# A change to a kernel

A Trainium2 kernel in Tile. Each change is traced through the code before it is run; then its result is given, and at the end why.

## The inputs

From the reference program:

~~~python
D_MODEL = 1024
BATCH = 1
SEQ = 256
DEPTH = 2
PLE_DIM = 256
N_BRANCHES = 3
POOL_WINDOWS = (2, 4, 8, 16)
POOL_GROUPS = 4
POOL_WIDTH = D_MODEL
POOL_GROUP_DIM = POOL_WIDTH // POOL_GROUPS
ATTN_GROUPS = ((128, 1), (512, 4), (2048, 16))
ATTN_HEADS_PER_GROUP = 4
ATTN_HEADS = ATTN_HEADS_PER_GROUP * len(ATTN_GROUPS)
ATTN_HEAD_DIM = 128
ATTN_WIDTH = ATTN_HEADS * ATTN_HEAD_DIM
ATTN_OUT_WIDTH = ATTN_HEADS_PER_GROUP * ATTN_HEAD_DIM
ALIBI_MAX_BIAS = 8.0
NEG_INF = -1e30
HGRN_HEADS = 8
HGRN_HEAD_DIM = 128
HGRN_WIDTH = HGRN_HEADS * HGRN_HEAD_DIM
HGRN_CHUNK = 32
FFN_HIDDEN = ((8 * D_MODEL + 3 * 256 - 1) // (3 * 256)) * 256
IN_SIZES = (POOL_WIDTH, ATTN_WIDTH, ATTN_WIDTH, ATTN_WIDTH,
            HGRN_WIDTH, HGRN_WIDTH, HGRN_WIDTH, HGRN_WIDTH, HGRN_WIDTH,
            N_BRANCHES * D_MODEL)
IN_WIDTH = sum(IN_SIZES)
DEEPNORM_ALPHA = (2 * DEPTH) ** 0.25
DEEPNORM_BETA = (8 * DEPTH) ** -0.25
LN_EPS = 1e-5
RMS_EPS = 1e-6
def setup_inputs(seed: int = 0) -> dict:
    key = jax.random.key(seed)
    ks = jax.random.split(key, 20)
    f32 = jnp.float32
    def dense(k, shape, fan_in, scale=1.0):
        return jax.random.normal(k, shape, f32) * (scale * fan_in ** -0.5)
    def gain(k, shape):
        return 1.0 + 0.02 * jax.random.normal(k, shape, f32)
    def small(k, shape):
        return 0.02 * jax.random.normal(k, shape, f32)
    return {
        "x": jax.random.normal(ks[0], (BATCH, SEQ, D_MODEL), f32),
        "p": jax.random.normal(ks[1], (DEPTH, BATCH, SEQ, PLE_DIM), f32),
        "w_in": dense(ks[2], (DEPTH, D_MODEL, IN_WIDTH), D_MODEL),
        "pool_w": dense(ks[3], (DEPTH, POOL_GROUPS, POOL_GROUP_DIM, POOL_GROUP_DIM), POOL_GROUP_DIM),
        "pool_scale": gain(ks[4], (DEPTH, POOL_WIDTH)),
        "w_branch_a": dense(ks[5], (DEPTH, POOL_WIDTH, D_MODEL), POOL_WIDTH),
        "w_branch_b": dense(ks[6], (DEPTH, ATTN_OUT_WIDTH, D_MODEL), ATTN_OUT_WIDTH),
        "w_branch_c": dense(ks[7], (DEPTH, HGRN_WIDTH, D_MODEL), HGRN_WIDTH),
        "hgrn_lb_logits": 0.5 * jax.random.normal(ks[8], (DEPTH, 2 * HGRN_WIDTH), f32),
        "hgrn_norm_w": gain(ks[9], (DEPTH, HGRN_WIDTH)),
        "w_out": dense(ks[10], (DEPTH, D_MODEL, D_MODEL), D_MODEL, DEEPNORM_BETA),
        "ln1_g": gain(ks[11], (DEPTH, D_MODEL)),
        "ln1_b": small(ks[12], (DEPTH, D_MODEL)),
        "w_ffn_gate": dense(ks[13], (DEPTH, D_MODEL, FFN_HIDDEN), D_MODEL),
        "w_ffn_up": dense(ks[14], (DEPTH, D_MODEL, FFN_HIDDEN), D_MODEL),
        "w_ffn_down": dense(ks[15], (DEPTH, FFN_HIDDEN, D_MODEL), FFN_HIDDEN, DEEPNORM_BETA),
        "w_ple_proj": dense(ks[16], (DEPTH, PLE_DIM, D_MODEL), PLE_DIM, DEEPNORM_BETA),
        "w_ple_gate": dense(ks[17], (DEPTH, D_MODEL, D_MODEL), D_MODEL),
        "ln2_g": gain(ks[18], (DEPTH, D_MODEL)),
        "ln2_b": small(ks[19], (DEPTH, D_MODEL)),
    }
def setup_inputs(seed=0):
    import zlib
    import numpy as np
    out = dict(_drawn_inputs(seed))
    spreads = {}
    factors = {'pool_scale': 8.0, 'hgrn_lb_logits': 8.0, 'hgrn_norm_w': 8.0}
    for name, (base, spread) in spreads.items():
        noise = np.random.default_rng([zlib.crc32(name.encode()), seed]).standard_normal(out[name].shape)
        drawn = base * np.exp(spread * noise) if base else spread * noise
        out[name] = __import__('jax').numpy.asarray(drawn.astype(out[name].dtype))
    for name, factor in factors.items():
        out[name] = (out[name] * factor).astype(out[name].dtype)
    return out
~~~

## The kernel

This version passes the check below. Parts that the changes do not touch are left out, as marked.

~~~python
from contextlib import ExitStack
import concourse.bass as bass
import concourse.tile as tile
from concourse import mybir
from concourse.masks import make_identity
from concourse._compat import with_exitstack
F32 = mybir.dt.float32
F32R = mybir.dt.float32r
I32 = mybir.dt.int32
AF = mybir.ActivationFunctionType
ALU = mybir.AluOpType
AX = mybir.AxisListType
P = 128
D = 1024
S = 256
KD = D // P
DEPTH = 2
ALPHA = (2 * DEPTH) ** 0.25
LN_EPS = 1e-5
RMS_EPS = 1e-6
FFN = 2816
NF = FFN // P
HEADS = 12
DH_SCALE = 128.0 ** -0.5
C_A, C_QA, C_KA, C_VA, C_QH, C_IH, C_FF, C_FB, C_GH, C_GATE = (
    0, 1024, 2560, 4096, 5632, 6656, 7680, 8704, 9728, 10752)
K_DIST = 0
K_MASK = K_DIST + 1024
K_TRIF = K_MASK + 544
K_TRIB = K_TRIF + 64
K_EDGE = K_TRIB + 64
K_END = K_EDGE + 4 * 16
def slope(h):
    return 2.0 ** (-8.0 * (h + 1) / HEADS)
# ... lines 35 to 63 left out
            c[:, K_EDGE + 16 * g + 8 + i] = w / (S - t + h)
    return c
@with_exitstack
def trunk(ctx: ExitStack, tc: tile.TileContext, x, p, w_in, pool_w, pool_scale, w_branch_a,
          w_branch_b, w_branch_c, hgrn_lb_logits, hgrn_norm_w, w_out, ln1_g, ln1_b, w_ffn_gate,
          w_ffn_up, w_ffn_down, w_ple_proj, w_ple_gate, ln2_g, ln2_b, consts, out):
    nc = tc.nc
    V, A, PE, G = nc.vector, nc.scalar, nc.tensor, nc.gpsimd
    ctx.enter_context(tc.manual_schedule(engines={
        mybir.EngineType.Activation, mybir.EngineType.DVE, mybir.EngineType.PE}))
    cst = ctx.enter_context(tc.tile_pool(name="cst", bufs=1))
    sl = ctx.enter_context(tc.tile_pool(name="sl", bufs=1))
    wp = ctx.enter_context(tc.tile_pool(name="wp", bufs=3))
    tp = ctx.enter_context(tc.tile_pool(name="tp", bufs=1))
    sm = ctx.enter_context(tc.tile_pool(name="sm", bufs=4))
    psg = ctx.enter_context(tc.tile_pool(name="psg", bufs=4, space=bass.MemoryType.PSUM))
    pst = ctx.enter_context(tc.tile_pool(name="pst", bufs=4, space=bass.MemoryType.PSUM))
    def slot(tag, shape, dt=F32):
        return sl.tile(shape, dt, tag=tag, name=tag)
    def work(shape, dt=F32):
        return tp.tile(shape, dt, tag="w", bufs=7, name="w")
    def misc(shape, dt=F32):
        return tp.tile(shape, dt, tag="m", bufs=4, name="m")
    def half2k(shape, dt=F32):
        return tp.tile(shape, dt, tag="h", bufs=10, name="h")
    def small(shape, tag):
        return sm.tile(shape, F32, tag=tag, name=tag)
    def gbank():
        return psg.tile([P, 512], F32, tag="g", name="g")
    def tbank():
        return pst.tile([P, 512], F32, tag="t", name="t")
    def f(ap):
        return ap.bitcast(F32)
    ident = cst.tile([P, P], F32, name="ident")
    make_identity(nc, ident)
    xt = slot("x", [P, 2, D])
    def load_x(t, hf):
        cs = slice(512 * hf, 512 * hf + 512)
        nc.sync.dma_start(out=xt[:, t, cs], in_=x[0, t * P:(t + 1) * P, cs])
    chunks = []
    def cols(w, c0):
        chunks.append((w[:, c0:c0 + 256].rearrange("(k p) c -> p k c", p=P), 8))
    def blk(w, r0, c0):
        chunks.append((w[r0:r0 + 512, c0:c0 + 512].rearrange("(k p) c -> p k c", p=P), 4))
    def rws(w, r0):
        chunks.append((w[r0:r0 + 256, :].rearrange("(k p) c -> p k c", p=P), 2))
    for l in range(DEPTH):
        def both(*c0s):
            for c0 in c0s:
                blk(w_in[l], 0, c0)
                blk(w_in[l], 512, c0)
# ... lines 115 to 130 left out
        for n in range(2):
            for k in range(2):
                blk(w_in[l], 512 * k, C_GATE + 1024 + 512 * n)
            blk(w_branch_b[l], 0, 512 * n)
        chunks.append((pool_w[l].rearrange("g (k p) c -> p (g k) c", p=P), 8))
        for n in range(2):
            for k in range(2):
# ... lines 138 to 151 left out
    NCH = len(chunks)
    raw, split = {}, {}
    pos = {"dma": 0, "split": 0, "use": 0}
    def dma_begin():
        i = pos["dma"]
        src, k = chunks[i]
        t = wp.tile([P, k, 2048 // k], F32, tag="raw", name="raw")
        raw[i] = t
        pos["dma"] += 1
        return k, lambda ks: nc.sync.dma_start(out=t[:, ks, :], in_=src[:, ks, :])
    def dma_chunk():
        if pos["dma"] < NCH:
            k, load = dma_begin()
            load(slice(0, k))
    def split_begin():
        i = pos["split"]
        k = chunks[i][1]
        t = raw.pop(i)
        hi = wp.tile([P, k, 2048 // k], F32R, tag="whi", name="whi")
        lo = wp.tile([P, k, 2048 // k], F32R, tag="wlo", name="wlo")
        split[i] = (hi, lo)
        pos["split"] += 1
        def hi_part(ks):
            A.activation(out=hi[:, ks, :], in_=t[:, ks, :], func=AF.Copy)
        def lo_part(ks):
            V.tensor_tensor(out=lo[:, ks, :], in0=t[:, ks, :], in1=f(hi[:, ks, :]), op=ALU.subtract)
            if ks.stop == k:
                dma_chunk()
        return k, hi_part, lo_part
    late = []
    def flush():
        if late:
            late.pop()()
    def split_chunk():
        flush()
        if pos["split"] < NCH:
            late.append(split_later())
    def split_later():
        k, hi_part, lo_part = split_begin()
        hi_part(slice(0, k))
        return lambda: lo_part(slice(0, k))
    def use_chunk():
        if pos["use"] == pos["split"] - 1:
            flush()
        i = pos["use"]
        pos["use"] += 1
        return split.pop(i)
    log = []
    tasks = []
    busy = []
    asleep = set()
    gated = set()
    credit = [0]
    live = [0]
    held = [0]
    scored = [0]
    def resume(t):
        try:
            c = next(t[1])
        except StopIteration:
            tasks.remove(t)
            return None
        if c is None:
            asleep.add(id(t))
        return c
    def amid(width=4):
        for t in tasks[:width]:
            if id(t) in asleep:
                asleep.discard(id(t))
                resume(t)
    def background(budget=3000, width=4):
        turn = 0
        credit[0] = min(credit[0] + budget, max(budget, 3000))
        while credit[0] > 0:
            act = [t for t in tasks[:width] if id(t) not in asleep]
            if not act:
                return
            t = act[turn % len(act)]
            turn += 1
            credit[0] -= resume(t) or 0
    def room(n):
        c = 0
        while held[0] + n > 10:
            amid()
            background(1000)
            c += 1
            assert c < 1000
        held[0] += n
        if c:
            log.append((pos["use"], "room", c))
    def banks_for(n):
        while live[0] + n > 4:
            yield None
        live[0] += n
    def free(n):
        live[0] -= n
    def finish(kind):
        n = 0
        while any(t[0] == kind for t in tasks):
            amid(8)
            background(10 ** 9, 8)
            n += 1
            assert n < 1000
        if n:
            log.append((pos["use"], kind, n))
    pend = []
    def step_end(then=None, budget=3000, banks=1, need=0):
        background(budget)
        if then is not None:
            pend.append((then, banks, need))
        while pend:
            fn, _, n = pend[0]
            if held[0] + n > 10 and sum(e[1] for e in pend) <= 2:
                break
            pend.pop(0)
            if n:
                room(n)
            fn()
        split_chunk()
    def mm3(ps, a, b, first, last):
        (ah, al), (bh, bl) = a, b
        PE.matmul(ps, lhsT=ah, rhs=bh, start=first, stop=False)
        PE.matmul(ps, lhsT=ah, rhs=bl, start=False, stop=False)
        PE.matmul(ps, lhsT=al, rhs=bh, start=False, stop=last)
    def gemm_cols(w, act, ps, nk=8, m0=0, nm=2):
        for m in range(nm):
            if m == 1:
                amid()
            for k in range(nk):
                ms = slice((m0 + m) * P, (m0 + m + 1) * P)
                mm3(ps[:, m * S:(m + 1) * S], (w[0][:, k, ms], w[1][:, k, ms]),
                    act(k), k == 0, k == nk - 1)
    def gemm_wide(w, ps):
        for m in range(2):
            ms = slice(m * P, (m + 1) * P)
            for k in range(KD):
                wide = (ps[m], w[0][:, k, ms], xx[:, k].rearrange("p a t -> p (a t)"))
                narrow = (ps[m][:, 0:S], w[1][:, k, ms], xx[:, k, 0, :])
                for i, (o, a, b) in enumerate((wide, narrow) if k == 0 else (narrow, wide)):
                    PE.matmul(o, lhsT=a, rhs=b, start=k == 0 and i == 0, stop=k == KD - 1 and i == 1,
                              skip_group_check=True)
    def joined(ps, dst):
        for m in range(2):
            A.activation(out=dst[:, m, :], in_=ps[m][:, 0:S], func=AF.Copy)
            V.tensor_tensor(out=dst[:, m, :], in0=dst[:, m, :], in1=ps[m][:, S:2 * S], op=ALU.add)
    def xk(k):
        return xh[:, k, :], xl[:, k, :]
    def xtok(k, t):
        return xh[:, k, t * P:(t + 1) * P], xl[:, k, t * P:(t + 1) * P]
    def xperm(k, t):
        return xh[:, k, t:S:2], xl[:, k, t:S:2]
    def tok_part(ps, w, i, n, act, t, passes=(0, 1, 2), ks=range(4)):
        if len(passes) == 3:
            order = [(k, p) for k in ks for p in passes]
        else:
            order = [(k, p) for p in passes for k in ks]
        for k, p in order:
            (ah, al), wh, wl = act(4 * i + k, t), w[0][:, k, :], w[1][:, k, :]
            a, b = ((ah, wh), (al, wh), (ah, wl))[p]
            PE.matmul(ps, lhsT=a, rhs=b, start=i == 0 and k == 0 and p == 0,
                      stop=i == n - 1 and k == 3 and p == 2)
    def tok_block(act, evac, n=2):
        ps = [gbank(), gbank()]
        for i in range(n):
            w = use_chunk()
            for t in range(2):
                tok_part(ps[t], w, i, n, act, t)
                if t == 0:
                    amid()
            step_end((lambda: [evac(t, ps[t]) for t in range(2)]) if i == n - 1 else None, banks=2)
    def split_to(hi, lo, src, scale=None):
        if scale is None:
            A.activation(out=hi, in_=src, func=AF.Copy)
            V.tensor_tensor(out=lo, in0=src, in1=f(hi), op=ALU.subtract)
        else:
            A.activation(out=hi, in_=src, func=AF.Copy, scale=scale)
            V.scalar_tensor_tensor(out=lo, in0=src, scalar=scale, in1=f(hi), op0=ALU.mult, op1=ALU.subtract)
    def newton(out, y, v, n):
        t = small([P, n], "rs_t")
        V.tensor_tensor(out=t, in0=y, in1=y, op=ALU.mult)
        V.tensor_tensor(out=t, in0=t, in1=v, op=ALU.mult)
        V.tensor_scalar(out=t, in0=t, scalar1=-0.5, scalar2=1.5, op0=ALU.mult, op1=ALU.add)
        V.tensor_tensor(out=out, in0=t, in1=y, op=ALU.mult)
    def rsqrt(out, v, n):
        y = small([P, n], "rs_y")
        G.tensor_tensor(out=y, in0=v, in1=mhalf.to_broadcast([P, n]) if n > 1 else mhalf, op=ALU.pow)
        newton(out, y, v, n)
    def turn_x(t, hf):
        ps = tbank()
        for k in range(4):
            PE.transpose(ps[:, k * P:(k + 1) * P], xt[:, t, (4 * hf + k) * P:(4 * hf + k + 1) * P], ident)
        return ps
    def split_x(t, hf, ps, hi=True, lo=True):
        v = ps.rearrange("p (k t) -> p k t", t=P)
        ks, ts_ = slice(4 * hf, 4 * hf + 4), slice(t * P, (t + 1) * P)
        if hi:
            A.activation(out=xh[:, ks, ts_], in_=v, func=AF.Copy)
        if lo:
            V.tensor_tensor(out=xl[:, ks, ts_], in0=v, in1=f(xh[:, ks, ts_]), op=ALU.subtract)
    def transpose_x(t, hf):
        split_x(t, hf, turn_x(t, hf))
    class Norm:
        def __init__(self, t, gb, scale):
            self.t, self.gb, self.scale = t, gb, scale
            self.st = small([P, 2, 6], "ln_st")
        def add(self, hf, ps):
            dst = xt[:, self.t, 512 * hf:512 * hf + 512]
            if self.scale is None:
                V.tensor_tensor(out=dst, in0=dst, in1=ps, op=ALU.add)
            else:
                V.scalar_tensor_tensor(out=dst, in0=dst, scalar=self.scale, in1=ps, op0=ALU.mult, op1=ALU.add)
            V.bn_stats(out=self.st[:, hf, :], in_=dst)
        def rest(self, then=None):
# ... lines 365 to 370 left out
            G.tensor_tensor(out=y, in0=ve, in1=mhalf, op=ALU.pow)
            cs = [slice(512 * hf, 512 * hf + 512) for hf in range(2)]
            for c in cs:
                V.scalar_tensor_tensor(out=xt[:, t, c], in0=xt[:, t, c], scalar=mv[:, 0:1], in1=gb[:, 0, c],
                                       op0=ALU.subtract, op1=ALU.mult)
            r = small([P, 1], "ln_r")
            newton(r, y, ve, 1)
            for hf, c in enumerate(cs):
                V.scalar_tensor_tensor(out=xt[:, t, c], in0=xt[:, t, c], scalar=r, in1=gb[:, 1, c],
                                       op0=ALU.mult, op1=ALU.add)
                if then is not None:
                    then(t, hf)
    def load_gb(tag, g, b):
        t = slot(tag, [P, 2, D])
        nc.scalar.dma_start(out=t[:, 0, :], in_=g[None, :].to_broadcast([P, D]))
        nc.scalar.dma_start(out=t[:, 1, :], in_=b[None, :].to_broadcast([P, D]))
        return t
    def hgrn_task(l, hp, q, ff, kf, fb, kb, vt, gt, oh, ol):
        F, B = attF, attB
        while busy:
            yield None
        busy.append(hp)
        dg, across = None, []
        smask = kc[:, K_MASK:K_MASK + 512]
        emask = kc[:, K_MASK + 1:K_MASK + 513]
        def c32(a):
            return a.rearrange("p (h b c u) -> p (h b) c u", h=2, c=2, u=32)
        def c4(a):
            return a.rearrange("p (h b c u) -> p h b c u", h=2, c=2, u=32)
        for d in range(2):
            fwd = d == 0
            e, la = (0, 1) if fwd else (1, 0)
            ft, kt = (ff, kf) if fwd else (fb, kb)
            f0 = ft[:, 1:513]
            Ct, Rt = work([P, 512]), work([P, 512])
            if fwd:
                V.tensor_tensor_scan(out=Ct, data0=smask, data1=f0, initial=0.0, op0=ALU.max, op1=ALU.mult)
                yield 1200
                V.tensor_tensor_scan(out=Rt[:, ::-1], data0=ft[:, 2:514][:, ::-1], data1=emask[:, ::-1],
                                     initial=0.0, op0=ALU.mult, op1=ALU.max)
            else:
                V.tensor_tensor_scan(out=Ct[:, ::-1], data0=emask[:, ::-1], data1=f0[:, ::-1],
                                     initial=0.0, op0=ALU.max, op1=ALU.mult)
                yield 1200
# ... lines 415 to 417 left out
            QI, KI = work([P, 512]), work([P, 512])
            C, R, q3, k3, q2, k2 = c32(Ct), c32(Rt), c32(q), c32(kt), c32(QI), c32(KI)
            V.reciprocal(out=q2[:, :, e, :], in_=R[:, :, e, :])
            yield 1730
# ... lines 422 to 432 left out
            QL = work([P, 2, 5, 64])
            KL = None
            qb = range(1, 4) if fwd else range(0, 3)
            kb_ = range(0, 3) if fwd else range(1, 4)
            for L, blks, src, intra, own, far, fac in (
                    (QL, qb, q, QI, e, la, Ct), (KL, kb_, kt, KI, la, e, Rt)):
                if L is None:
                    L = KL = work([P, 2, 5, 64])
                b0 = blks[0]
                dst = L[:, :, 0:5:2, :].rearrange("p h b (c u) -> p h b c u", u=32)
                def v(a):
                    return c4(a)[:, :, b0:b0 + 3]
                V.tensor_tensor(out=dst[:, :, :, own, :], in0=v(src)[:, :, :, own, :],
                                in1=v(fac)[:, :, :, own, :], op=ALU.mult)
                V.tensor_tensor(out=dst[:, :, :, far, :], in0=v(intra)[:, :, :, far, :],
                                in1=tot[:, :, b0:b0 + 3, own, :].to_broadcast([P, 2, 3, 32]), op=ALU.mult)
                yield 600
            t64 = small([P, 2, 4, 1], "t64")
            V.tensor_tensor(out=t64, in0=tot[:, :, :, 0, :], in1=tot[:, :, :, 1, :], op=ALU.mult)
            for L, lo_side, sc in ((QL, not fwd, 2 if fwd else 1), (KL, fwd, 1 if fwd else 2)):
                s_pos, d_pos = (0, 1) if lo_side else (4, 3)
                V.tensor_tensor(out=L[:, :, d_pos, :], in0=L[:, :, s_pos, :],
                                in1=t64[:, :, sc, :].to_broadcast([P, 2, 64]), op=ALU.mult)
            held[0] -= 5 * d
            yield 650
            yield None
            if dg is None:
                yield from banks_for(1)
                dg = tbank()
            else:
                yield from banks_for(2)
            for h in range(2):
                for b in range(4):
                    cs = slice(h * S + 64 * b, h * S + 64 * b + 64)
                    po, co = 64 * (b % 2), d * S + (2 * h + b // 2) * 64
                    PE.matmul(dg[po:po + 64, co:co + 64], lhsT=KI[:, cs], rhs=QI[:, cs], start=True, stop=True)
            across.append((QL, KL))
            if d == 0:
                continue
            cr, lg = tbank(), tbank()
            for h in range(2):
                for t in range(2):
                    co = (2 * h + t) * 64
                    for po, (Q, K) in zip((0, 64), across):
                        PE.matmul(cr[po:po + 64, co:co + 64], lhsT=K[:, h, 4 * t, :], rhs=Q[:, h, 4 * t, :],
                                  start=True, stop=True)
            for h in range(2):
                for e, (Q, K) in enumerate(across):
                    qp = Q[:, h, 2:4, :] if e == 0 else Q[:, h, 1:3, :]
                    kp = K[:, h, 1:3, :] if e == 0 else K[:, h, 2:4, :]
                    co = (2 * h + e) * P
                    PE.matmul(lg[:, co:co + P], lhsT=kp.rearrange("p b u -> p (b u)"),
                              rhs=qp.rearrange("p b u -> p (b u)"), start=True, stop=True)
            if d == 1:
                busy.clear()
        for d, t, k in ((0, F, K_TRIF), (1, B, K_TRIB)):
            V.copy_predicated(out=t, mask=kc[:, k:k + 64].bitcast(I32)[:, None, :].to_broadcast([P, 4, 64]),
                              data=dg[:, d * S:(d + 1) * S].rearrange("p (g c) -> p g c", c=64))
            yield 330
        at = misc([P, 4, P])
        al = misc([P, 4, P])
        for hf in range(2):
            r = slice(64 * hf, 64 * hf + 64)
            A.activation(out=at[r, :, 64 * (1 - hf):64 * (1 - hf) + 64],
                         in_=cr[r, 0:256].rearrange("p (g c) -> p g c", c=64), func=AF.Copy)
            V.tensor_tensor(out=at[r, :, 64 * hf:64 * hf + 64], in0=F[r], in1=B[r], op=ALU.add)
        A.activation(out=al, in_=lg.rearrange("p (g c) -> p g c", c=P), func=AF.Copy)
        free(3)
        yield 850
        yield None
        while l not in gated:
            yield None
        yield from banks_for(1)
        po = tbank()
        for t in range(2):
            for h in range(2):
                hs = slice((2 * hp + h) * P, (2 * hp + h + 1) * P)
                o = po[:, (2 * t + h) * P:(2 * t + h + 1) * P]
                PE.matmul(o, lhsT=at[:, 2 * h + t, :], rhs=vt[:, t, hs], start=True, stop=False)
                PE.matmul(o, lhsT=al[:, 2 * h + 1 - t, :], rhs=vt[:, 1 - t, hs], start=False, stop=True)
        ms = small([P, 4], "ms")
        sq = misc([P, 512])
        for i in range(4):
            A.activation(out=sq[:, i * P:(i + 1) * P], in_=po[:, i * P:(i + 1) * P], func=AF.Square,
                         accum_out=ms[:, i:i + 1])
        V.tensor_scalar(out=ms, in0=ms, scalar1=1.0 / P, scalar2=RMS_EPS, op0=ALU.mult, op1=ALU.add)
        r = small([P, 4], "rms")
        y = small([P, 4], "rs_y")
        G.tensor_tensor(out=y, in0=ms, in1=mhalf.to_broadcast([P, 4]), op=ALU.pow)
        yield 300
        newton(r, y, ms, 4)
        yield 600
        for t in range(2):
            for h in range(2):
                hs = slice((2 * hp + h) * P, (2 * hp + h + 1) * P)
                i = 2 * t + h
                V.scalar_tensor_tensor(out=gt[:, t, hs], in0=po[:, i * P:(i + 1) * P], scalar=r[:, i:i + 1],
                                       in1=gt[:, t, hs], op0=ALU.mult, op1=ALU.mult)
            yield 800
        free(1)
        yield None
        yield from banks_for(1)
        pt = tbank()
        for h in range(2):
            hs = slice((2 * hp + h) * P, (2 * hp + h + 1) * P)
            for t in range(2):
                PE.transpose(pt[:, h * S + t * P:h * S + (t + 1) * P], gt[:, t, hs], ident)
        for h in range(2):
            k = 2 * hp + h
            nw = vec[:, 16 + 8 * l + k:17 + 8 * l + k]
            split_to(oh[:, k, :], ol[:, k, :], pt[:, h * S:(h + 1) * S], nw)
            if h == 1:
                free(1)
            yield 400
    def attn_task(j, qs, ks, va, vb, ob):
        hh = j % 2
        sj = slope(j)
        js = slice(j * P, (j + 1) * P)
        yield None
        yield from banks_for(2)
        pss = []
        for t in range(2):
            ts_ = slice(hh * S + t * P, hh * S + (t + 1) * P)
            ps = tbank()
            PE.matmul(ps[:, 0:256], lhsT=qs[0][:, ts_], rhs=ks[0][:, hh * S:(hh + 1) * S], start=True, stop=True)
            PE.matmul(ps[:, 256:384], lhsT=qs[1][:, ts_], rhs=ks[1][:, ts_], start=True, stop=True)
            PE.matmul(ps[:, 384:512], lhsT=qs[2][:, ts_], rhs=ks[2][:, ts_], start=True, stop=True)
            pss.append(ps)
        scored[0] += 1
        if scored[0] % 2 == 0:
            held[0] -= 6
        parts = []
        for t, ps in enumerate(pss):
            sc = misc([P, 512])
            mx = small([P, 1], "mx")
            V.tensor_tensor_reduce(out=sc, in0=ps, in1=kc[:, K_DIST + 512 * t:K_DIST + 512 * t + 512],
                                   scale=sj, scalar=-3.0e38, op0=ALU.subtract, op1=ALU.max, accum_out=mx)
            nm = small([P, 1], "nm")
            V.tensor_scalar(out=nm, in0=mx, scalar1=-1.0, scalar2=None, op0=ALU.mult)
            den = small([P, 1], "den")
            A.activation(out=sc, in_=sc, func=AF.Exp, bias=nm, accum_out=den)
            free(1)
            parts.append((sc, den))
            yield 900
        for sc, den in parts:
            rd = small([P, 1], "rd")
            V.reciprocal(out=rd, in_=den)
            V.tensor_scalar(out=sc, in0=sc, scalar1=rd, scalar2=None, op0=ALU.mult)
            yield 500
        pts = []
        for sc, den in parts:
            yield None
            yield from banks_for(1)
            pp = tbank()
            for i in range(4):
                PE.transpose(pp[:, i * P:(i + 1) * P], sc[:, i * P:(i + 1) * P], ident)
            pt = misc([P, 512])
            A.activation(out=pt, in_=pp, func=AF.Copy)
            free(1)
            pts.append(pt)
        yield None
        yield from banks_for(1)
        po = tbank()
        for t, pt in enumerate(pts):
            o = po[:, t * P:(t + 1) * P]
            PE.matmul(o, lhsT=va[:, 0, js], rhs=pt[:, 0:P], start=True, stop=False)
            PE.matmul(o, lhsT=va[:, 1, js], rhs=pt[:, P:2 * P], start=False, stop=False)
            PE.matmul(o, lhsT=va[:, t, 512 + j * P:512 + (j + 1) * P], rhs=pt[:, 2 * P:3 * P], start=False, stop=False)
            PE.matmul(o, lhsT=vb[:, t, js], rhs=pt[:, 3 * P:4 * P], start=False, stop=True)
        src = po[:, 0:S].rearrange("p (r i) -> p r i", r=2)
        def nat(a):
            return a.rearrange("p (i r) -> p r i", r=2)
        split_to(nat(ob[:, 0, j, :]), nat(ob[:, 1, j, :]), src)
        free(1)
        yield 400
    def pool_task(l, g, a, mix):
        while busy or scored[0] < 4 * l + 4:
            yield None
        busy.append(g)
        w = 2 << g
        h = w // 2
        cur = a
        lo = 0
        n = 272
        for s in range(g + 1):
            nxt = work([P, 2, 272])
            sh = 1 if s == 0 else 1 << (s - 1)
            l2 = lo + sh
            r2 = n if s == 0 else n - sh
            right = 0 if s == 0 else sh
            V.tensor_tensor(out=nxt[:, :, l2:r2], in0=cur[:, :, l2 - sh:r2 - sh],
# ... lines 624 to 635 left out
        yield 850
        while held[0] + 2 > 10:
            yield None
        held[0] += 2
# ... lines 640 to 647 left out
    _, load0 = dma_begin()
# ... lines 649 to 654 left out
    _, load1 = dma_begin()
# ... lines 656 to 660 left out
    kc = cst.tile([P, K_END], F32, name="kc")
    vec = cst.tile([P, 64], F32, name="vec")
    lb = cst.tile([P, 16], F32, name="lb")
    omlb = cst.tile([P, 16], F32, name="omlb")
    mhalf = cst.tile([P, 1], F32, name="mhalf")
    attF = cst.tile([P, 4, 64], F32, name="attF")
    attB = cst.tile([P, 4, 64], F32, name="attB")
    def load_constants():
        nc.sync.dma_start(out=kc, in_=consts)
        rows = tp.tile([64, P], F32, tag="h", bufs=10, name="rows")
        for i, src in enumerate((pool_scale, hgrn_norm_w)):
            nc.sync.dma_start(out=rows[16 * i:16 * i + 16, :], in_=src.rearrange("l (k p) -> (l k) p", p=P))
        nc.sync.dma_start(out=rows[32:64, :], in_=hgrn_lb_logits.rearrange("l (k p) -> (l k) p", p=P))
        psc = tbank()
        PE.transpose(psc[:, 0:64], rows, ident[0:64, 0:64])
        V.tensor_copy(out=vec, in_=psc[:, 0:64])
        lbm = cst.tile([P, 16], F32, name="lbm")
        lbe = cst.tile([P, 2, 16], F32, name="lbe")
        lbd = cst.tile([P, 16], F32, name="lbd")
        V.memset(mhalf, -0.5)
        V.tensor_tensor(out=lbm, in0=vec[:, 32:48], in1=vec[:, 48:64], op=ALU.max)
        for l in range(2):
            V.tensor_tensor(out=lbe[:, l, :], in0=vec[:, 32 + 16 * l:48 + 16 * l], in1=lbm, op=ALU.subtract)
        A.activation(out=lbe, in_=lbe, func=AF.Exp)
        V.tensor_tensor(out=lbd, in0=lbe[:, 0, :], in1=lbe[:, 1, :], op=ALU.add)
        V.reciprocal(out=lbd, in_=lbd)
# ... lines 687 to 693 left out
    for l in range(DEPTH):
        vt = slot("s4", [P, 2, D])
        gt = slot("s5", [P, 2, D])
        def ev(hf, t, ps):
            A.activation(out=vt[:, t, 512 * hf:512 * hf + 512], in_=ps, func=AF.Copy)
        if l == 0:
            still = work([P, 512])
            V.memset(still, 0.0)
            def spin(n):
                for _ in range(n):
                    PE.matmul(idle[:, 0:S], lhsT=still[:, 0:P], rhs=still[:, 0:S], start=True, stop=True)
            idle = tbank()
            spin(3)
            ps = [gbank(), gbank()]
# ... lines 708 to 711 left out
            def piece(k):
                hi_part(slice(k, k + 1))
                lo_part(slice(k, k + 1))
# ... lines 715 to 743 left out
        else:
            ws = [use_chunk() for _ in range(3)]
            ps = [[gbank(), gbank()] for _ in range(2)]
            def go(t, hf, i, passes=(0, 1, 2)):
                tok_part(ps[t][hf], ws[2 * hf + i], i, 2, xtok, t, passes)
# ... lines 749 to 767 left out
            split_chunk()
            ws.append(use_chunk())
            for t in range(2):
                go(t, 1, 1)
# ... lines 772 to 776 left out
        for hp in range(4):
# ... lines 778 to 780 left out
            def ev_q(ps=ps_q, five=five):
                q = half2k([P, 512])
                A.activation(out=q, in_=ps, func=AF.Sigmoid)
                V.tensor_tensor(out=q, in0=q, in1=ps, op=ALU.mult)
                five.append(q)
            step_end(ev_q, need=1)
            for d in range(2):
                ps = gbank()
                gemm_cols(use_chunk(), xk, ps)
                def ev_f(ps=ps, d=d, hp=hp, five=five):
                    ft, kt = half2k([P, 514]), half2k([P, 512])
                    A.activation(out=ft[:, 1:513], in_=ps, func=AF.Sigmoid)
                    V.tensor_scalar(out=ft[:, 0:514:513], in0=ft[:, 1:513:511], scalar1=1.0, scalar2=1.0,
                                    op0=ALU.max, op1=ALU.min)
                    A.activation(out=kt, in_=ps, func=AF.Sigmoid, scale=-1.0)
                    if l > 0:
                        for h in range(2):
# ... lines 798 to 803 left out
                    if d == 1:
                        tasks.append(("hgrn", hgrn_task(l, hp, *five, vt, gt, oh, ol)))
                step_end(ev_f, need=2)
            if hp == 0:
                for hf in range(2):
                    def ev(t, ps, hf=hf):
                        s = misc([P, 512])
                        A.activation(out=s, in_=ps, func=AF.Sigmoid)
                        V.tensor_tensor(out=gt[:, t, 512 * hf:512 * hf + 512], in0=ps, in1=s, op=ALU.mult)
                        if hf == 1 and t == 1:
                            gated.add(l)
                    tok_block(xtok, ev)
            for g in {1: (0, 1), 3: (2,)}.get(hp, ()):
                def ev(t, ps, g=g):
                    dst = va[:, t, 512 * g:512 * g + 512] if g < 2 else vb[:, t, :]
                    A.activation(out=dst, in_=ps, func=AF.Copy)
                tok_block(xperm, ev)
        ob = slot("s8", [P, 2, 4, S], F32R)
        for jp in range(2):
            qk = []
            for i in range(6):
                ps = gbank()
                gemm_cols(use_chunk(), xk, ps)
                def ev_qk(ps=ps, jp=jp, i=i, qk=qk):
                    t = half2k([P, 512])
                    for h in range(2):
                        A.activation(out=t[:, h * S:(h + 1) * S].rearrange("p (r i) -> p r i", r=2),
                                     in_=ps[:, h * S:(h + 1) * S].rearrange("p (i r) -> p r i", r=2),
                                     func=AF.Copy, scale=DH_SCALE / slope(2 * jp + h) if i < 3 else 1.0)
                    qk.append(t)
                    if i == 5:
                        for h in range(2):
                            tasks.append((f"attn{jp}", attn_task(2 * jp + h, qk[0:3], qk[3:6], va, vb, ob)))
                step_end(ev_qk, 3300, need=1)
        mix = {}
        for g in range(4):
            ps = gbank()
            gemm_cols(use_chunk(), xk, ps)
            def ev_a(ps=ps, g=g):
                a = half2k([P, 2, 272])
                A.activation(out=a[:, :, 8:264], in_=ps.rearrange("p (m t) -> p m t", t=S), func=AF.Copy)
                for c0 in (0, 264):
                    V.tensor_scalar(out=a[:, :, c0:c0 + 8], in0=a[:, :, 8:16], scalar1=0.0, scalar2=0.0,
                                    op0=ALU.max, op1=ALU.min)
                tasks.append(("pool", pool_task(l, g, a, mix)))
            step_end(ev_a, need=1)
        finish("hgrn")
        mg = slot("s4", [P, 2, D])
        def gate(ps, s):
            A.activation(out=s, in_=ps, func=AF.Tanh, scale=0.5)
            return s
        def branch(n, gates, act, first=False, pieces=2, then=None):
            def ev_gate(t, ps):
                gate(ps, gates[:, t, :])
            def ev(t, ps):
                s, dst = gates[:, t, :], mg[:, t, 512 * n:512 * n + 512]
                if first:
                    V.scalar_tensor_tensor(out=dst, in0=s, scalar=1.0, in1=ps, op0=ALU.add, op1=ALU.mult)
                else:
                    V.scalar_tensor_tensor(out=s, in0=s, scalar=1.0, in1=ps, op0=ALU.add, op1=ALU.mult)
                    V.tensor_tensor(out=dst, in0=dst, in1=s, op=ALU.add)
            tok_block(xtok, ev_gate)
            tok_block(act, ev, n=pieces)
        def tok_of(hi, lo):
            return lambda k, t: (hi(k)[:, t * P:(t + 1) * P], lo(k)[:, t * P:(t + 1) * P])
        for n in range(2):
            branch(n, slot("s5", [P, 2, 512]), tok_of(lambda k: oh[:, k, :], lambda k: ol[:, k, :]), first=True)
        finish("attn1")
        for n in range(2):
# ... lines 873 to 878 left out
        for g in range(4):
            ps = tbank()
            mh, ml = mix[g]
            for m in range(2):
# ... lines 883 to 893 left out
        def turn(n):
            for j in (2 * n, 2 * n + 1):
                ps = tbank()
                for k in range(2):
                    for t in range(2):
                        c0 = (2 * j + k) * P
                        PE.transpose(ps[:, k * S + t * P:k * S + (t + 1) * P], mg[:, t, c0:c0 + P], ident)
                ks = slice(2 * j, 2 * j + 2)
                v = ps.rearrange("p (k t) -> p k t", t=S)
                A.activation(out=mh[:, ks, :], in_=v, func=AF.Copy, scale=0.5)
                V.scalar_tensor_tensor(out=ml[:, ks, :], in0=v, scalar=0.5, in1=f(mh[:, ks, :]),
                                       op0=ALU.mult, op1=ALU.subtract)
        def turn_later(n):
            yield None
            turn(n)
            yield 1300
        for n in range(2):
            branch(n, slot("s8", [P, 2, 512]), tok_of(lambda k: ph[:, k, :], lambda k: pl_[:, k, :]))
            if n == 0:
                tasks.append(("turn", turn_later(0)))
        tpp = slot("s8", [P, 2, 2, S], F32R)
        tph, tpl = tpp[:, 0], tpp[:, 1]
        ps = tbank()
        for k in range(2):
            for t in range(2):
                PE.transpose(ps[:, k * S + t * P:k * S + (t + 1) * P], pT[:, t, k * P:(k + 1) * P], ident)
        split_to(tph.rearrange("p k t -> p (k t)"), tpl.rearrange("p k t -> p (k t)"), ps)
        gb = load_gb("s5", ln1_g[l], ln1_b[l])
        def rows_gemm(n, act, norms, between=None):
            banks = [[gbank(), gbank()], [gbank(), gbank()]]
            def part(i, w, t, hf, ks=(0, 1)):
                cs = slice(512 * hf, 512 * hf + 512)
                for k in ks:
                    mm3(banks[t][hf], act(2 * i + k, t), (w[0][:, k, cs], w[1][:, k, cs]),
                        i == 0 and k == 0, i == n - 1 and k == 1)
            for i in range(n - 2):
                w = use_chunk()
                for t in range(2):
                    for hf in range(2):
                        part(i, w, t, hf)
                if i == 0 and between is not None:
                    between()
                step_end()
# ... lines 937 to 945 left out
        class Handover:
# ... lines 947 to 959 left out
            def finish(self):
                self.ps = [turn_x(1, hf) for hf in range(2)]
                for hf in range(2):
                    split_x(1, hf, self.ps[hf], lo=False)
            def finish_lo(self):
                for hf in range(2):
                    split_x(1, hf, self.ps[hf], hi=False)
        finish("turn")
        norms = [Norm(t, gb, ALPHA) for t in range(2)]
# ... lines 969 to 972 left out
        for t in range(2):
            for hf in range(2):
                ps = gbank()
                cs = slice(512 * hf, 512 * hf + 512)
                for k in range(2):
                    tk = slice(t * P, (t + 1) * P)
                    mm3(ps, (tph[:, k, tk], tpl[:, k, tk]), (w[0][:, k, cs], w[1][:, k, cs]), k == 0, k == 1)
                A.activation(out=pl2[:, t, cs], in_=ps, func=AF.Copy, scale=0.5)
        def ev(hf, t, ps):
            cs = slice(512 * hf, 512 * hf + 512)
            s = gate(ps, misc([P, 512]))
            V.scalar_tensor_tensor(out=s, in0=s, scalar=1.0, in1=pl2[:, t, cs], op0=ALU.add, op1=ALU.mult)
            V.scalar_tensor_tensor(out=xt[:, t, cs], in0=xt[:, t, cs], scalar=ALPHA, in1=s,
                                   op0=ALU.mult, op1=ALU.add)
        ws = [use_chunk(), use_chunk()]
        ps = [gbank(), gbank()]
        def go(t, i, passes=(0, 1, 2)):
            tok_part(ps[t], ws[i], i, 2, xtok, t, passes)
# ... lines 991 to 1007 left out
        hs = [slot(tag, [P, 2, 4, S], F32R) for tag in ("sa", "sb", "s4", "s5", "s8")]
        hs.append(slot("s7", [P, 2, 2, S], F32R))
        for c in range(NF // 2):
            pg, pu = [gbank(), gbank()], [tbank(), tbank()]
            gemm_wide(use_chunk(), pg)
            s, u = misc([P, 2, S]), misc([P, 2, S])
            def ev_g():
                joined(pg, s)
                A.activation(out=s, in_=s, func=AF.Silu)
            def ev_u():
                joined(pu, u)
                V.tensor_tensor(out=s, in0=s, in1=u, op=ALU.mult)
                i = 2 * (c % 2)
                split_to(hs[c // 2][:, 0, i:i + 2, :], hs[c // 2][:, 1, i:i + 2, :], s)
# ... lines 1022 to 1028 left out
        def store(t, hf):
            cs = slice(512 * hf, 512 * hf + 512)
            nc.sync.dma_start(out=out[0, t * P:(t + 1) * P, cs], in_=xt[:, t, cs])
        def hact(k, t):
            a = hs[k // 4]
            tk = slice(t * P, (t + 1) * P)
            return a[:, 0, k % 4, tk], a[:, 1, k % 4, tk]
        norms = [Norm(t, gb, None) for t in range(2)]
        if not last:
            norm1 = Handover(norms, *rows_gemm(NF // 2, hact, norms))
        else:
# ... lines 1040 to 1046 left out
_INS = ['x', 'p', 'w_in', 'pool_w', 'pool_scale', 'w_branch_a', 'w_branch_b', 'w_branch_c',
        'hgrn_lb_logits', 'hgrn_norm_w', 'w_out', 'ln1_g', 'ln1_b', 'w_ffn_gate', 'w_ffn_up',
        'w_ffn_down', 'w_ple_proj', 'w_ple_gate', 'ln2_g', 'ln2_b']
_OUTS = [((1, S, D), 'float32')]
def kernel(**inputs):
    import numpy as _np
    import concourse.bacc as _bacc
    import concourse.tile as _tile
    from concourse import mybir as _mybir
    from concourse.bass_utils import run_bass_kernel_spmd as _run
    nc = _bacc.Bacc("TRN2", target_bir_lowering=False, num_devices=1)
    arrays, args = {}, []
    given = {name: inputs[name] for name in _INS}
    given["consts"] = constants()
    for name, a in given.items():
        a = _np.ascontiguousarray(a)
        arrays[f"in_{name}_dram"] = a
        args.append(nc.dram_tensor(f"in_{name}_dram", a.shape, _mybir.dt.from_np(a.dtype), kind="ExternalInput").ap())
    for i, (shape, dtype) in enumerate(_OUTS):
        dt = _mybir.dt.from_np(_np.dtype(dtype))
        args.append(nc.dram_tensor(f"out_{i}_dram", shape, dt, kind="ExternalOutput").ap())
    with _tile.TileContext(nc) as tc:
        trunk(tc, *args)
    r = _run(nc, [arrays], core_ids=[0])
    got = tuple(r.results[0][f"out_{i}_dram"] for i in range(len(_OUTS)))
    return got[0]
~~~

## The check

Each version is built for the chip and then run in the instruction-level simulator with its race detector on. The run must end, and the outputs must be finite and agree with the reference within bounds. A version can fail by a data race, a semaphore race, a deadlock, NaN or inf, wrong values, a read of memory that it has not written, or a refusal by the build. The simulator fills memory that was never written with NaN and refuses most reads of bytes that still belong to an earlier tile. Tile gives a tile its slot at its first write; tiles of one tag take their slots in the order in which the code first writes them, while other ready work may be reordered; a deadlock over slots is found when the kernel is built.

## Change 1, to the kernel above

~~~diff
--- before.py
+++ after.py
@@ -200,6 +200,7 @@
     tasks = []
     busy = []
     asleep = set()
+    queued = []
     gated = set()
     credit = [0]
     live = [0]
@@ -215,6 +216,8 @@
             asleep.add(id(t))
         return c
     def amid(width=4):
+        while queued and live[0] < 4:
+            queued.pop(0)()
         for t in tasks[:width]:
             if id(t) in asleep:
                 asleep.discard(id(t))
@@ -390,7 +393,7 @@
         while busy:
             yield None
         busy.append(hp)
-        dg, across = None, []
+        dgs, across = [], []
         smask = kc[:, K_MASK:K_MASK + 512]
         emask = kc[:, K_MASK + 1:K_MASK + 513]
         def c32(a):
@@ -455,17 +458,24 @@
                                 in1=t64[:, :, sc, :].to_broadcast([P, 2, 64]), op=ALU.mult)
             held[0] -= 5 * d
             yield 650
-            yield None
-            if dg is None:
-                yield from banks_for(1)
-                dg = tbank()
+            def diagonal(d=d, KI=KI, QI=QI):
+                if d == 0:
+                    live[0] += 1
+                    dgs.append(tbank())
+                for h in range(2):
+                    for b in range(4):
+                        cs = slice(h * S + 64 * b, h * S + 64 * b + 64)
+                        po, co = 64 * (b % 2), d * S + (2 * h + b // 2) * 64
+                        PE.matmul(dgs[0][po:po + 64, co:co + 64], lhsT=KI[:, cs], rhs=QI[:, cs],
+                                  start=True, stop=True)
+            if d == 0:
+                queued.append(diagonal)
             else:
+                yield None
+                while not dgs:
+                    yield None
                 yield from banks_for(2)
-            for h in range(2):
-                for b in range(4):
-                    cs = slice(h * S + 64 * b, h * S + 64 * b + 64)
-                    po, co = 64 * (b % 2), d * S + (2 * h + b // 2) * 64
-                    PE.matmul(dg[po:po + 64, co:co + 64], lhsT=KI[:, cs], rhs=QI[:, cs], start=True, stop=True)
+                diagonal()
             across.append((QL, KL))
             if d == 0:
                 continue
@@ -485,6 +495,7 @@
                               rhs=qp.rearrange("p b u -> p (b u)"), start=True, stop=True)
             if d == 1:
                 busy.clear()
+        dg = dgs[0]
         for d, t, k in ((0, F, K_TRIF), (1, B, K_TRIB)):
             V.copy_predicated(out=t, mask=kc[:, k:k + 64].bitcast(I32)[:, None, :].to_broadcast([P, 4, 64]),
                               data=dg[:, d * S:(d + 1) * S].rearrange("p (g c) -> p g c", c=64))
~~~

### Trace

1. Hunks in order.
   - `queued = []`: a new Python list of closures.
   - `amid`: pops closures while `live[0] < 4`, ahead of resuming sleeping tasks.
   - `hgrn_task` head: `dg` becomes the list `dgs`, one per generator.
   - Diagonal block: the 8 matmuls per direction move into `diagonal(d, KI, QI)`. Direction 0 queues it and takes one "t" bank when it runs. Direction 1 sleeps, waits for `dgs`, takes two banks and calls it. The "w" tiles `QI`, `KI` of direction 0 are now read at a later place in the code.
   - `dg = dgs[0]` before `copy_predicated`.

2. Does the closure bind the right tiles? `def diagonal(d=d, KI=KI, QI=QI)` fixes all three at definition, so direction 1's rebinding cannot reach it. `h`, `b`, `cs`, `po`, `co` are its own locals. `dgs` belongs to one generator call and is never rebound. For d = 0, h = 1, b = 3: `cs` = 448:512, `po` = 64, `co` = 0 + (2+1)*64 = 192. For d = 1 the columns start at 256. These are the removed block's regions, with the same operands. Closed by the default arguments.

3. Is bank counting preserved? Removed: `yield from banks_for(1)` and `dg = tbank()`. Added: the test `live[0] < 4` in `amid`, then `live[0] += 1` and `dgs.append(tbank())`. One bank is admitted only when at most three are live. Direction 1 adds two through `banks_for(2)`; `diagonal()` with d = 1 adds none; `cr, lg` follow. Then `free(3)`. The sum is 1 + 2 - 3 = 0.

4. Can `dgs[0]` be indexed while empty? Direction 1 has `while not dgs: yield None` ahead of `diagonal()`, and `dg = dgs[0]` comes after both directions. Each sleep is ended by an `amid`, which pops the queue before it resumes the task. Two closures queued at once would need two tasks in their directions together; `while busy` admits one until `busy.clear()`, which follows direction 1's matmuls. Closed by `while not dgs`; `busy` only keeps two closures from being queued at once.

5. Can the builder's Python loop spin for ever on a queued closure? That needs `live[0]` to stay at 4 with no holder progressing. A scored attention task holding banks runs to its `free(1)` lines without needing another bank. A previous `hgrn_task` holding three reaches `free(3)` after yields with costs only. When it holds `po` it likewise frees it without new banks. Holders therefore drain.

6. The main change is in the "w" slots, `bufs=7`. Direction 0 writes Ct, Rt, QI, KI, QL, KL: six tiles. QL and KL live until the cross matmuls of direction 1; QI and KI live until the direction-0 diagonal. Ct and Rt are last seen as `fac` on the Vector engine. Direction 1 then wants Ct', Rt', QI' (4 + 3 = 7 slots, they fit) and KI' (an eighth). KI' therefore waits for the queued diagonal to release QI or KI. Previously the sleep put that diagonal in the code ahead of Ct'; now Ct', Rt', QI' can precede it, which fits, and KI' could precede it too. Lines 415 to 417 and 422 to 432 are left out, so any further tile there cannot be counted.

7. Can KI' be written in the code ahead of the diagonal in ordinary steps? The diagonal is queued in the resume that yields 1200. The backward branch's second scan follows, with its cost unseen. Then comes `V.reciprocal(out=q2...)` with `yield 1730`, and KI' can be written only afterwards, if `q2` is the first of the pair as printed. Credit is at most 3000, or 3300 in the q/k steps: 3300 - 1200 - 1730 = 370. A second scan of the same length priced like the first makes it negative, so the background call ends before KI'. The next background call is preceded by `amid`: `gemm_cols` calls it at `m == 1`, `tok_block` at `t == 0`, `room` before `background(1000)`. So the diagonal is emitted first whenever `live[0] < 4` there.

8. Is `live[0]` 4 at such an `amid`? An attention task takes 2 and, in the same resume, runs the first score tile through `free(1)` before `yield 900`. Two of them leave 2 live, or 3 beside a previous head pair's `po`. The three banks of a previous head pair go back after two yields of 330, while the new pair must first go through direction 0 with costs of thousands. A full house exactly at this point looks unlikely on the printed costs, though the attention order is dynamic.

9. If KI' did get ahead, would the engines lock? The Vector queue would stand at KI' until PE runs the diagonal. PE would have to reach it past GEMMs emitted between, which need `lo_part` subtractions and evacuations that might sit behind KI' on the Vector engine. The kernel's `tc.manual_schedule` lists PE, so PE could not skip those GEMMs. That is the real deadlock route, open only if an `amid` is missed or skipped.

10. `finish("hgrn")` is the one place with unlimited credit: `background(10 ** 9, 8)` can carry a task from direction 0 through KI' without an `amid`. Nothing but tasks runs there, and tasks emit PE work only after sleeping, so the next `amid` emits the diagonal with no GEMM between. KI' then waits on a PE instruction whose predecessors on PE were emitted before KI' and depend only on earlier work. Its bank would have to be free without a reader behind KI'. By rough count the head pairs cost about 20 thousand each, and about 31 steps of 3000 or more follow the first one, so the last pair should be past direction 0 here. No cycle shows.

11. Do the lost waits expose a race? Tile traces PE's reads of QI and KI, so the slot release still follows the diagonal, and the bank's reader `copy_predicated` follows both directions' matmuls. Running the closure in `amid` disturbs no accumulation group: at `m == 1`, m = 0's group is complete; in `tok_block` a group can be open, but the groups are in separate banks. It writes a "t" bank, never the "g" bank in use. Clearing written-bits with `start=True` inside `dg` leaves data alone, as the skill's PSUM page states, and nothing there accumulates.

12. Neighbours and other tag users: `pool_task` also takes "w" tiles, but waits on `busy`, which stays set from before direction 0 until PE's last read of these tiles is emitted. `held[0] -= 5 * d` still precedes the sleep, and no half-size tile is read by the diagonal.

13. Weighing: values, banks and regions are unchanged. The riskiest new access is PE's late read of direction 0's `KI`/`QI` against the first write of KI' with seven slots. It is held by the 1200 and 1730 yields and by the `amid` ahead of each background call. The remaining fault would be a slot deadlock if some `amid` finds four live banks or the unseen lines hold another tile. The forecast is a pass.

Verdict before the run: it passes the check (chance of passing: 73 in 100).

### Result

The version deadlocked.

~~~text
DeadlockException: Deadlock detected!
Tile m_2741 (needed by I-2743, InstCustomDveAnt from kernel.py::579) is waiting for a slot of tag 'm' (without tag= or offset=, a tile's tag is its name) of pool 'tp' (bufs=4); all of that tag's slots are held by m_2649, m_2656, m_2724, m_2731.
Tile raw_2815 (needed by I-2816, InstDMACopy from kernel.py::161) is waiting for a slot of tag 'raw' (without tag= or offset=, a tile's tag is its name) of pool 'wp' (bufs=3); all of that tag's slots are held by raw_2538, raw_2607, raw_2689.
Tile t_2845 (needed by I-2846, InstMatmult from kernel.py::609) is waiting for a slot of tag 't' (without tag= or offset=, a tile's tag is its name) of pool 'pst' (bufs=4); all of that tag's slots are held by t_2733, t_2737, t_2748, t_2752.
If the tiles on a line above must be live at the same time, raise bufs= for their tag or give some of them another tag.
  line 1079, in kernel: with _tile.TileContext(nc) as tc:
~~~

## Trying a fix

Line 579 is the `tensor_tensor_reduce` of `attn_task`. Counting numbers, its scores are t_2733 and t_2737 and its `sc` is m_2741; t_2748 and t_2752 are a fourth attention task's scores. The held m_2649, m_2656, m_2724, m_2731 are spaced as `pt` tiles: two each of two earlier tasks, kept until their `po` matmuls. Line 609 is such a matmul, and t_2845 waits for a bank. So m_2741 waits for `po`, `po` for a score bank, and that bank for the reduce. raw_2815 is likely stalled behind it. `banks_for` counts banks; nothing counts "m" tiles. Queuing the diagonal removed an HGRN sleep and likely moved the tasks into this phase. Each attention task needs two "m" tiles, so at most two may be between scores and `po`; a gate there also keeps the queued diagonal.

~~~diff
--- before.py
+++ after.py
@@ -203,4 +203,5 @@
     queued = []
     gated = set()
+    attending = [0]
     credit = [0]
     live = [0]
@@ -561,4 +562,7 @@
         js = slice(j * P, (j + 1) * P)
         yield None
+        while attending[0] >= 2:
+            yield None
+        attending[0] += 1
         yield from banks_for(2)
         pss = []
@@ -611,4 +615,5 @@
             PE.matmul(o, lhsT=va[:, t, 512 + j * P:512 + (j + 1) * P], rhs=pt[:, 2 * P:3 * P], start=False, stop=False)
             PE.matmul(o, lhsT=vb[:, t, js], rhs=pt[:, 3 * P:4 * P], start=False, stop=True)
+        attending[0] -= 1
         src = po[:, 0:S].rearrange("p (r i) -> p r i", r=2)
         def nat(a):
~~~

Two admitted tasks hold at most 2 + 2 = 4 "m" tiles, and a third writes its scores only after an earlier task's `po` matmuls stand in the code, so the printed cycle is gone. Later scoring keeps six half-size tiles longer; with four pool inputs that is 10, the limit. The pool tasks start later, their left-out lines cannot be counted, and an HGRN task's `at` and `al` are still outside the gate. A pass is more likely than not. Chance of passing: 76 in 100.

The patched version passed the check.

The pass confirms that bounding the attention tasks removes this cycle; it was not run on a chip. That the removed sleep shifted the tasks was not tested alone. The patch cures the fault and keeps the queued diagonal. It gives up the overlap of a third head's scores with two heads still short of `po`. The uncounted `at`, `al` and `sq` of `hgrn_task` are another place to mend.

## Why change 1 failed

The rule comes from the message (`bufs=4`) and the code: a tile of a shared tag may be written only where a slot can come free without work that itself waits behind that write. `yield None` between `pt` and `po` lets one `amid` write other heads' scores first. These lines stand in the passing kernel, where only the turn order protected them.

On a chip. The build stops while the instructions are being ordered, so no program exists and nothing reaches a chip.

The trace in hindsight. Step 5 is true of the Python loop it asks about, but it stopped there: "A scored attention task holding banks runs to its `free(1)` lines without needing another bank." The task needs no bank but does need `sc = misc([P, 512])`, from a tag of four, and `free(1)` is a Python count made when code is written, not the release of a slot. No step counted tag `m`; steps 6 to 10 and 13 put the slot danger in `w`, which the message does not name.

Step 8 treated attention only as a bank user: it called four live banks unlikely and noted that the attention order is dynamic, but did not ask what a changed order does to tag `m`. Step 9 had part of the shape, Vector waiting on a Matmul that itself waits for Vector, but on the wrong tag and with GEMMs in place of a held bank, so its "the real deadlock route" and step 13's "remaining fault" were false. Step 10 is also false in calling `finish("hgrn")` the one place with unlimited credit: `finish("attn1")` and `finish("turn")` pass the same budget, though no `hgrn_task` is left by then.

To carry over. When a change adds, moves or removes a sleep in a cooperative task scheduler, or otherwise shifts the order of its tasks, recount every tag the interleaved tasks share, not only those the diff touches: a counter such as `live` guards one tag, and others may rest on turn order alone.
